# A change to a kernel

A Trainium2 kernel in Tile for eight cores. Each change is traced through the code before it is run; then its result is given, and at the end why.

## The inputs

From the reference program:

~~~python
D_MODEL = 1024
BATCH = 1
SEQ = 256
DEPTH = 2
GRID_W = 64
CTX_LEN = 256
HEAD_DIM = 64
D_MIX = D_MODEL
CONV_CH = D_MIX // 4
NA_HEADS = (3 * D_MIX // 8) // HEAD_DIM
NA_DIM = NA_HEADS * HEAD_DIM
SW_HEADS = (D_MIX - CONV_CH - NA_DIM) // HEAD_DIM
SW_KV_HEADS = 2
SW_DIM = SW_HEADS * HEAD_DIM
SW_KV_DIM = SW_KV_HEADS * HEAD_DIM
CONV_WIDTH = 3
NA_WIN_R = 8
NA_WIN_C = 16
NA_QB = 16
NA_KB = NA_QB + NA_WIN_C
SW_RADIUS = 128
SW_BLOCK = 128
ROPE_THETA = 10000.0
D_FF = 2816
N_EXPERTS = 8
TOP_K = 2
D_FF_EXPERT = 3584
N_DENSE = (DEPTH + 1) // 2
N_MOE = DEPTH // 2
EPS = 1e-6
NEG_INF = -1e30
Q_SPLITS = [CONV_CH, 2 * CONV_CH, 3 * CONV_CH, 3 * CONV_CH + NA_DIM]
KV_OFF = 3 * CONV_CH + NA_DIM + SW_DIM
KV_SPLITS = [NA_DIM, 2 * NA_DIM, 2 * NA_DIM + SW_KV_DIM]
KV_WIDTH = 2 * NA_DIM + 2 * SW_KV_DIM
D_IN = KV_OFF + KV_WIDTH
kernel_name = "hybrid_ctxprefix_conv_natten_swa_moe"
_drawn_inputs = setup_float32
def setup_float32(seed: int = 0) -> dict:
    key = jax.random.key(0)
    ks = iter(jax.random.split(key, 24))
    def nrm(shape, scale):
        return jax.random.normal(next(ks), shape, jnp.float32) * scale
    return {
        'x': nrm((BATCH, SEQ, D_MODEL), 1.0),
        'c': nrm((BATCH, D_MODEL), 1.0),
        'ctx': nrm((BATCH, CTX_LEN, D_MODEL), 1.0),
        'c_ctx': nrm((D_MODEL,), 1.0),
        'w_ada': nrm((DEPTH, D_MODEL, 6 * D_MODEL), 0.5 * D_MODEL ** -0.5),
        'b_ada': nrm((DEPTH, 6 * D_MODEL), 0.02),
        'g_norm1': 1.0 + nrm((DEPTH, D_MODEL), 0.02),
        'g_norm2': 1.0 + nrm((DEPTH, D_MODEL), 0.02),
        'w_in': nrm((DEPTH, D_MODEL, D_IN), D_MODEL ** -0.5),
        'conv_w': nrm((DEPTH, CONV_WIDTH, CONV_CH), CONV_WIDTH ** -0.5),
        'na_rpb': nrm((DEPTH, NA_HEADS, 2 * NA_WIN_R - 1, 2 * NA_WIN_C - 1), 0.1),
        'sw_sink': nrm((DEPTH, SW_HEADS), 0.5),
        'g_mix': 1.0 + nrm((DEPTH, D_MIX), 0.02),
        'w_out': nrm((DEPTH, D_MIX, D_MODEL), D_MIX ** -0.5),
        'ffn_w_gate': nrm((N_DENSE, D_MODEL, D_FF), D_MODEL ** -0.5),
        'ffn_w_up': nrm((N_DENSE, D_MODEL, D_FF), D_MODEL ** -0.5),
        'ffn_w_down': nrm((N_DENSE, D_FF, D_MODEL), D_FF ** -0.5),
        'w_router': nrm((N_MOE, D_MODEL, N_EXPERTS), D_MODEL ** -0.5),
        'moe_w_gate': nrm((N_MOE, N_EXPERTS, D_MODEL, D_FF_EXPERT), D_MODEL ** -0.5),
        'moe_w_up': nrm((N_MOE, N_EXPERTS, D_MODEL, D_FF_EXPERT), D_MODEL ** -0.5),
        'moe_w_down': nrm((N_MOE, N_EXPERTS, D_FF_EXPERT, D_MODEL), D_FF_EXPERT ** -0.5),
        'g_final': 1.0 + nrm((D_MODEL,), 0.02),
    }
def setup_float32(seed=0):
    import zlib
    import numpy as np
    out = dict(_drawn_inputs(seed))
    spreads = {}
    factors = {'g_norm1': 3.727,
     'g_norm2': 3.225,
     'na_rpb': 8.0,
     'sw_sink': 8.0,
     'g_mix': 4.162,
     'g_final': 2.737}
    for name, (base, spread) in spreads.items():
        noise = np.random.default_rng([zlib.crc32(name.encode()), seed]).standard_normal(out[name].shape)
        drawn = base * np.exp(spread * noise) if base else spread * noise
        out[name] = __import__('jax').numpy.asarray(drawn.astype(out[name].dtype))
    for name, factor in factors.items():
        out[name] = (out[name] * factor).astype(out[name].dtype)
    return out
def setup_inputs():
    return {k: jnp.asarray(v).astype(jnp.bfloat16) for k, v in setup_float32(0).items()}
~~~

## The kernel

This version passes the check below. Parts that the changes do not touch are left out, as marked.

~~~python
import numpy as np
import ml_dtypes
import concourse.bass as bass
from concourse import mybir
from contextlib import ExitStack
BF = mybir.dt.bfloat16
F16 = mybir.dt.float16
F32 = mybir.dt.float32
I16 = mybir.dt.int16
I32 = mybir.dt.int32
U32 = mybir.dt.uint32
ALU = mybir.AluOpType
# ... lines 13 to 31 left out
def _masks():
    q = np.arange(256)
    cq, ck = (q % 64)[:, None], (q % 64)[None, :]
    cs = np.clip(cq - 8, 0, 48)
# ... lines 36 to 43 left out
def _tables():
    t = np.arange(256)
    inv = (10000.0 ** (-np.arange(16, dtype=np.float32) / 16)).astype(np.float32)
    row = (t // 64).astype(np.float32)[:, None] * inv
# ... lines 48 to 59 left out
def _packed():
    rev = np.zeros((128, 128), np.float32)
    rot = np.zeros((128, 128), np.float32)
    for qq in range(128):
        i, c = qq // 64, qq % 64
        rev[64 * (1 - i) + 63 - c, qq] = 1.0
        if qq % 32 < 16:
            rot[qq + 16, qq] = -1.0
# ... lines 68 to 73 stand in the diff
    out = outs[0]
# ... lines 75 to 80 stand in the diff
        NW = 11
        pp = es.enter_context(tc.psum_pool(name="psum", bufs=1))
        ET = mybir.EngineType
# ... lines 84 to 92 left out
        def big(shape, dt, name):
            return wk.tile(shape, dt, name=name, tag="ring", bufs=NW)
        la = wk.tile([128, 10240], I16, name="la", tag="la", bufs=1)
        la_at = [0]
        def la_tile(cols, dt):
            n = cols * mybir.dt.size(dt) // 2
            v = la[:, la_at[0]:la_at[0] + n]
            la_at[0] += n
            assert la_at[0] <= 10240
            return v if dt == I16 else v.bitcast(dt)
        chunks = []
        DEPTH_DMA = 4
        def bulk(dst, src):
            ins_ = Q.dma_start(out=dst, in_=src)
            if len(chunks) >= DEPTH_DMA:
                tc.add_manual_dep(ins_.ins, chunks[-DEPTH_DMA].ins.name, mybir.DependencyInfo(mybir.DependencyClass.Sync, mybir.DependencyReason.DATA), reason="a short DMA queue in front of the exchanges")
            chunks.append(ins_)
        ccb = cp.tile([128, 2], BF, name="ccb")
        wada = {}
        xt = {}
        Q.dma_start(out=ccb[:, 0:1], in_=ins["c"].rearrange("o p -> p o"))
        S.dma_start(out=ccb[:, 1:2], in_=ins["c_ctx"][:].unsqueeze(1))
        S.preload_act_table_set("natural_log_exp_and_others")
        wada[0, 0] = big([128, 2048], BF, "wada00")
        Q.dma_start(out=wada[0, 0][:], in_=ins["w_ada"][0, :, 0:2048])
        xt[0] = big([128, 2, 1024], BF, "xt0")
        Q.dma_start(out=xt[0][:], in_=ins["x"][0].rearrange("(t p) f -> p t f", p=128))
        pk = cp.tile([128, 512], BF, name="pk")
        Q.dma_start(out=pk[:], in_=d_pk[:, :])
        identb, rev, tri, rot = (pk[:, 128 * i:128 * i + 128] for i in range(4))
        rows1 = cp.tile([96, 128], BF, name="rows1")
        S.dma_start(out=rows1[:], in_=ins["b_ada"].rearrange("l (b c) -> (l b) c", c=128))
        rows2 = cp.tile([40, 128], BF, name="rows2")
        S.dma_start(out=rows2[0:16, :], in_=ins["g_norm1"].rearrange("l (b c) -> (l b) c", c=128))
        S.dma_start(out=rows2[16:32, :], in_=ins["g_norm2"].rearrange("l (b c) -> (l b) c", c=128))
        S.dma_start(out=rows2[32:40, :], in_=ins["g_final"].rearrange("(b c) -> b c", c=128))
        zb = cp.tile([128, 512], BF, name="zb")
        V.memset(zb[:], 0.0)
        epst = cp.tile([128, 1], F32, name="epst")
        V.memset(epst[:], EPS)
        onef = cp.tile([128, 1], F32, name="onef")
        V.memset(onef[:], 1.0)
        onesb = cp.tile([128, 1], BF, name="onesb")
# ... lines 136 to 143 stand in the diff
                T.matmul(wbank[:], lhsT=zb[:, 0:128], rhs=zb[:], start=True, stop=True)
        pid = nc.partition_id()
        s = pid % 2
# ... lines 147 to 149 left out
        s1 = (1 - s).with_bounds(min_val=0, max_val=1)
        cex = cp.tile([128, 2], F32, name="cex")
        S.activation(cex[:], ccb[:], ACT.Exp, scale=-1.0)
        V.tensor_scalar_add(cex[:], cex[:], 1.0)
        V.reciprocal(cex[:], cex[:])
        cact = cp.tile([128, 2], F16, name="cact")
        V.tensor_tensor(out=cact[:], in0=cex[:], in1=ccb[:], op=ALU.mult)
        hA = p * 3 + s * 2
        hB = p * 3 + 1
# ... lines 159 to 165 stand in the diff
                v = flat[bass.ds(off, 1)]
                for j in range(2):
                    ap = bass.AP(tensor=v.tensor, offset=v.offset + 31 * j - 48, ap=[[1, 64], [31, 4], [1, 64]])
                    eng.dma_start(out=f[64 * j:64 * j + 64], in_=ap)
                rpf[l, u] = f
        win = [None, None]
        WQ, WK, WC, WV = 0, 128, 256, 352
        def load_win(l):
            w = win[l] = big([128, 8, 480], BF, f"win{l}")
            src = ins["w_in"][l].rearrange("(k p) c -> p k c", p=128)
            def ld(lo, n, off, mx):
                off = off.with_bounds(min_val=0, max_val=mx)
                if l:
                    bulk(w[:, :, lo:lo + n], src[:, :, bass.ds(off, n)])
                else:
# ... lines 181 to 186 stand in the diff
            ld(WV, 64, 1920 + b * 192 + s * 128 + a * (512 - b * 128 - s * 128), 2496)
            ld(WV + 64, 64, 1984 + b * 192 + a * (448 - b * 128), 2496)
            for j in range(3):
                ld(WC + 32 * j, 32, 256 * j + pid * 32, 256 * j + 224)
            yield
        tab = la_tile(516, F32)
        cos, sin = tab[:, 0:256], tab[:, 256:512]
        f8, fsk, osk = tab[:, 512:513], tab[:, 513:514], tab[:, 514:515]
        mask2 = cp.tile([128, 2, 256], BF, name="mask2")
        xt[1] = big([128, 2, 1024], BF, "xt1")
# ... lines 197 to 205 stand in the diff
            n_coll[0] += 1
            with tc.collective(replica_groups=RG, shared_outs=[dst], sems=1, stream=f"s{n_coll[0]}") as cc:
                (r,) = cc.sems
                if rearrange:
                    inc = cc.remote_dma_broadcast_einops(dst, src, remote_sem=r, rearrange="R p S f -> S p R f")
                else:
                    inc = cc.remote_dma_broadcast_einops(dst, src, remote_sem=r, repeat="R p f -> S p R f")
# ... lines 213 to 220 left out
        def ada_gather(pt, n):
            src = wk.tile([128, 2 * n], F32, name="adasrc", tag="adasrc", bufs=1)
# ... lines 223 to 247 left out
        G.dma_start(out=gmc[:], in_=ins["g_mix"][:, bass.ds(pid * 32, 32)].rearrange("l c -> c l"))
        G.dma_start(out=wrt[:], in_=ins["w_router"][0].rearrange("(k p) e -> p k e", p=128))
# ... lines 250 to 262 left out
        ident = cp.tile([128, 128], F16, name="ident")
        identf = cp.tile([128, 128], F32, name="identf")
# ... lines 265 to 268 left out
        xres = {st: cp.tile([128, 256], F32, name=f"xres{st}") for st in range(2)}
        xTp = {}
        aall = cp.tile([128, 8, 2], F32, name="aall")
        def rstd(ssum_ap, n, inv_n, nm):
            ln = wk.tile([128, n], F32, name="ln" + nm, tag="rst_l", bufs=3)
            S.activation(ln[:], ssum_ap, ACT.Ln, scale=inv_n, bias=epst[:])
            r = wk.tile([128, n], F32, name="r" + nm, tag=f"rst_r{n}", bufs=4)
            S.activation(r[:], ln[:], ACT.Exp, scale=-0.5)
            return r, ln
        def sumsq_v(st):
            V.tensor_tensor_reduce(out=junk2, in0=xt[st][:, 0, :], in1=xt[st][:, 0, :], scale=1.0, scalar=0.0, op0=ALU.mult, op1=ALU.add, accum_out=ssx[:, st, 0:1])
        def sumsq_s(st):
# ... lines 281 to 301 stand in the diff
            yy[st] = y
        def own_residual(st):
            pt = pst()
            for t in range(2):
                T.matmul(pt[:, t * 128:(t + 1) * 128], lhsT=xt[st][:, t, bass.ds(pid * 128, 128)], rhs=identb, start=True, stop=True)
            V.tensor_copy(xres[st][:], pt[:, 0:256])
# ... lines 308 to 310 left out
        def split(r, n, nm):
            hl = wk.tile([128, 2, n], BF, name="hl" + nm, tag=f"hl{n}", bufs=2)
            V.tensor_copy(hl[:, 0, :], r)
            V.tensor_tensor(out=hl[:, 1, :], in0=r, in1=hl[:, 0, :], op=ALU.subtract)
            return hl
        def bcast(hl, cols, pt):
            for i, c in enumerate(cols):
                for h in range(2):
                    T.matmul(pt[:, i * 128:(i + 1) * 128], lhsT=hl[:, h, c:c + 1].to_broadcast([128, 128]), rhs=identb, start=h == 0, stop=h == 1)
# ... lines 320 to 333 stand in the diff
            S.copy(Rb[st][:], pt[:, 0:256])
# ... lines 335 to 341 stand in the diff
        def shift_rows(l, j, w_ap, n):
            pt = mm()
            for k in range(8):
                T.matmul(pt[0:64, 0:n], lhsT=shz[l, j][:, k, :], rhs=w_ap[:, k, :], start=k == 0, stop=k == 7)
            br = la_tile(n, F16)
            S.copy(br[0:64, :], pt[0:64, 0:n])
            return br
        brow = {}
        bias = {}
# ... lines 351 to 357 stand in the diff
                T.matmul(pt[:, 0:256], lhsT=rev, rhs=rpf[l, u][:].rearrange("p r c -> p (r c)"), start=True, stop=True)
# ... lines 359 to 365 stand in the diff
            kT[l] = wk.tile([128, 512], F16, name=f"kT{l}", tag="kT", bufs=1)
            vv[l] = wk.tile([128, 4, 128], F16, name=f"vv{l}", tag="vv", bufs=1)
        def proj(l, st, c0, M):
            pt = mm()
            for k in range(8):
                T.matmul(pt[0:M, 0:256], lhsT=win[l][:, k, c0:c0 + M], rhs=yy[st][:, k, 0:256], start=k == 0, stop=l == 0 and k == 7)
            return pt
# ... lines 373 to 375 left out
        def proj_v(l, st):
            pv = mm()
# ... lines 378 to 384 left out
        def put_v(l, st, pv):
            if l == 0:
                S.copy(vv[l][:, 2 * st:2 * st + 2, :], pv[:, 0:256].rearrange("p (t c) -> p t c", t=2))
            else:
                for t in range(2):
                    S.activation(vv[l][:, 2 * st + t, :], pv[:, t * 128:(t + 1) * 128], ACT.Copy, scale=rcol[st][:, t:t + 1])
# ... lines 391 to 401 left out
        def rope_sum(q16, pr, outs_):
            t1 = wk.tile([128, 256], F32, name="rt1", tag="rt1", bufs=1)
            V.tensor_tensor(out=t1[:], in0=q16[:], in1=cos, op=ALU.mult)
            t2 = wk.tile([128, 256], F32, name="rt2", tag="rt2", bufs=1)
# ... lines 406 to 412 left out
        def conv_in(l, st, pc):
            e = wk.tile([32, 2, 256], F32, name="cvx", tag=f"snd{st}", bufs=1)
            S.copy(e[:, 0, :], pc[64:96, 0:256])
            S.copy(e[:, 1, :], pc[32:64, 0:256])
            if l:
                for j in (0, 0, 1):
                    G.tensor_tensor(out=e[:, j, :], in0=e[:, j, :], in1=Rb[st][0:32, :], op=ALU.mult)
            u = ucv[st]
            V.tensor_tensor(out=u[:, 1:257], in0=pc[0:32, 0:256], in1=e[:, 0, :], op=ALU.mult)
            return pc, u, e
        def conv_taps(l, st, pc, u, e):
# ... lines 424 to 426 left out
            V.tensor_tensor(out=y[:], in0=pc[0:32, 256:512], in1=e[:, 1, :], op=ALU.mult)
            return y
        def conv_out(l, y, pay, po):
            for hh in range(2):
                S.activation(pay[64 + 32 * hh:96 + 32 * hh, 128:256], y[:, 128 * hh:128 * hh + 128], ACT.Copy, scale=gmcf[:, l:l + 1])
            sq = wk.tile([32, 256], BF, name="cvsq", tag="cvsq", bufs=1)
# ... lines 433 to 439 stand in the diff
        def mixer(l, st, qo, conv, fill):
            nk = 4 if st == 0 else 2
# ... lines 442 to 444 left out
            payi = wk.tile([128, 264], I16, name="pay", tag=f"pay{st}", bufs=1)
            pay = payi[:].bitcast(F16)
            po = pss()
# ... lines 448 to 453 left out
            def soft(u):
                negm = wk.tile([128, 1], F32, name="negm", tag="negm", bufs=4)
                V.tensor_tensor_reduce(out=spt[u][:, c0:512], in0=pS[u][:, 0:W], in1=bias[l, u] if st == 0 else zb[:, 0:256],
                                       scale=-0.125, scalar=nsink[:, u // 2, l:l + 1], op0=ALU.add, op1=ALU.min, accum_out=negm[:])
# ... lines 458 to 471 left out
            def values(u):
                for kt in range(nk):
                    T.matmul(po[rows[u], qc[u]], lhsT=vv[l][:, (kt if st == 0 else 2 + kt), rows[u]], rhs=PT[u][:, kt * 128:(kt + 1) * 128], start=kt == 0, stop=kt == nk - 1)
# ... lines 475 to 477 left out
            soft(1)
            fill()
# ... lines 480 to 492 stand in the diff
            g_ = gm[:, l:l + 1]
            sq = wk.tile([128, 256], BF, name="asq", tag="asq", bufs=2)
            S.activation(sq[0:64, :], po[0:64, 0:256], ACT.Square)
            V.tensor_scalar_mul(pay[0:64, 0:256], po[0:64, 0:256], g_[0:64])
            fill()
# ... lines 498 to 500 left out
            T.matmul(po[:, 257:258], lhsT=sq[0:64, 128:256], rhs=onesb[0:64, :], start=True, stop=True)
            T.matmul(po[:, 256:257], lhsT=sq[:, 0:128], rhs=onesb[:], start=True, stop=True)
            p32 = payi[:, 256:264].bitcast(F32)
            V.tensor_copy(p32[:, 2:4], po[:, 258:260])
            V.tensor_copy(p32[:, bass.ds(s1, 1)], po[:, 257:258])
            V.tensor_copy(p32[:, bass.ds(s, 1)], po[:, 256:257])
# ... lines 507 to 524 stand in the diff
            V.tensor_copy(gcol[:], colsT[:].rearrange("p (g k) -> p g k", k=8)[:, :, bass.ds(pid, 1)].rearrange("p g o -> p (g o)"))
        def own_ada(l, j0, j1):
            V.tensor_copy(adao[l][:, j0:j1, :],
                          ada[l][:].rearrange("p (j f) t -> p j f t", j=6)[:, j0:j1, bass.ds(pid, 1), :].rearrange("p j o t -> p j (o t)"))
# ... lines 529 to 532 left out
        def outproj(l, st, mx, fill):
            w = wout[l]
            sv = mx[:, :, 256:264].bitcast(F32)
            ms = wk.tile([128, 3, 2], F32, name="ms", tag="ms", bufs=2)
            V.tensor_reduce(ms[:, 0, :], sv[:, :, 2:4].rearrange("p r c -> p c r"), axis=AX.X, op=ALU.add)
            V.tensor_reduce(ms[:, 1:3, :], sv[:, :, 0:2].rearrange("p (g q) c -> p g c q", g=2), axis=AX.X, op=ALU.add)
            r, _ = rstd(ms[:].rearrange("p g c -> p (g c)"), 6, 1.0 / 384, "o")
            hl = split(r[:], 6, "o")
            m16 = mx[:].bitcast(F16)
            res = []
# ... lines 543 to 549 stand in the diff
            bcast(hl, range(4), p1)
            S.copy(R[:, 0:512], p1[:])
            for g in range(2):
                po = mm()
                for blk in range(2):
                    for i in range(4):
# ... lines 556 to 578 stand in the diff
            sq = wk.tile([128, 256], BF, name="xsq", tag="xsq", bufs=2)
            S.activation(sq[:], xres[st][:], ACT.Square)
            V.tensor_scalar_mul(y[:, 0:256], xres[st][:], acol)
            pt = pst()
            for t in range(2):
                T.matmul(pt[:, t:t + 1], lhsT=sq[:, t * 128:(t + 1) * 128], rhs=onesb[:], start=True, stop=True)
            V.tensor_copy(yi[:, 256:260].bitcast(F32), pt[:, 0:2])
            yai = wk.tile([128, 8, 260], I16, name="yall", tag=f"yall{st}", bufs=1)
            gather(yai[:], yi[:])
            yy[st] = yai[:].bitcast(F16)
            return yai
# ... lines 590 to 601 left out
        class Ffn:
# ... lines 603 to 605 left out
            def gate_up(self, m):
                st = self.st
                r0 = 32 * st
                M = 128 if m < 2 else 96
# ... lines 610 to 618 left out
                R = Rb[st]
                g_ = wk.tile([128, 256], F32, name="fgn", tag="fgn", bufs=2)
                V.tensor_tensor(out=g_[0:M, :], in0=pg[0:M, 0:256], in1=R[0:M, :], op=ALU.mult)
                e_ = wk.tile([128, 256], F32, name="fex", tag="fex", bufs=2)
# ... lines 623 to 627 left out
            def down(self):
                st = self.st
                snd = wk.tile([128, 8, 256], F16, name="snd", tag=f"snd{st}", bufs=1)
                for f2 in range(4):
                    pd = mm()
                    for ff in range(2):
                        f = 2 * f2 + ff
                        for m in range(3):
                            M = 128 if m < 2 else 96
# ... lines 637 to 645 left out
            def reduce(self):
                st = self.st
                pa = mm()
                for r in range(8):
                    T.matmul(pa[:, 0:256], lhsT=ident[:], rhs=self.rcv[:, r, :], start=r == 0, stop=r == 7)
# ... lines 651 to 672 stand in the diff
            if j < 2:
                gu = big([128, 4, 896], BF, f"gu{j}")
                for c0, nm in ((0, "moe_w_gate"), (448, "moe_w_up")):
                    src = ins[nm][0, e].rearrange("(k p) f -> p k f", p=128)
                    for h in range(2):
                        bulk(gu[:, 2 * h:2 * h + 2, c0:c0 + 448], src[:, 4 * j + 2 * h:4 * j + 2 * h + 2, :])
                ew[e, j] = gu
            else:
                wd = big([128, 3, 1024], BF, "wd")
                src = ins["moe_w_down"][0, e]
# ... lines 683 to 686 left out
        def load_pieces(q0, q1):
            for q in range(q0, min(q1, 24)):
                load_piece(q)
        def small(shape, nm, dt=F32):
# ... lines 691 to 693 left out
        route = Route()
        def route_consts():
# ... lines 696 to 701 left out
            hl = split(ada[1][:, 24:32, 0], 8, "sh")
# ... lines 703 to 712 left out
            route.sw = cp.tile([128, 8], F32, name="swr")
# ... lines 714 to 717 left out
        def send_tok(diag, extra, nm):
# ... lines 719 to 738 left out
            R, _ = rstd(st[:, :, extra], 2, 1.0 / 1024, nm)
            return ya[:].bitcast(F16), st, R
        def receive_tokens():
            ya, st, R = route.ya, route.st, route.R
# ... lines 743 to 751 left out
            V.tensor_copy(ixf[:], ix[:, :, 0:2])
            e1, e2 = small([128, 2, 8], "e1"), small([128, 2, 8], "e2")
# ... lines 754 to 770 stand in the diff
            V.tensor_copy(cnt[0:1, 8:16], pq[0:1, 8:16])
            lp = small([128, 2, 8], "lp")
            V.scalar_tensor_tensor(lp[:].rearrange("p t e -> p (t e)"), in0=pq[:, 16:32], scalar=1.0,
                                   in1=sl[:, :, 0:8], op0=ALU.add, op1=ALU.mult)
            base = small([128, 8], "bs")
            V.tensor_copy(base[:], pq[:, 8:16])
# ... lines 777 to 783 left out
        def gates():
# ... lines 785 to 789 left out
            t1 = small([128, 2], "gt1")
# ... lines 791 to 794 left out
        def combine_matrix():
# ... lines 796 to 798 left out
            sj = small([128, 2, 2], "sj")
            for j, e_ in ((0, route.e1), (1, route.e2)):
                m_ = small([128, 2, 8], f"sjm{j}")
                V.tensor_tensor(out=m_[:], in0=ap_[:], in1=e_[:], op=ALU.mult)
                V.tensor_reduce(sj[:, j, :], m_[:], axis=AX.X, op=ALU.add)
            sg = wk.tile([128, 4, 256], F16, name="sg", tag="mx0", bufs=1)
# ... lines 805 to 812 stand in the diff
                for t in range(2):
                    T.matmul(pt[:, t * 128:(t + 1) * 128], lhsT=gt[:, t, j * 128:(j + 1) * 128], rhs=ident[:], start=True, stop=True)
                V.tensor_copy(sg[:, j, :], pt[:, 0:256])
            route.sg = sg
# ... lines 817 to 822 left out
        def experts():
            PE_, AC_, DV_ = mybir.EngineType.PE, mybir.EngineType.Activation, mybir.EngineType.DVE
# ... lines 825 to 835 left out
            def prep(e):
                n = nc.values_load(route.cnt[0:1, e:e + 1], engines=[PE_, AC_], min_val=1, max_val=256, skip_runtime_bounds_check_because=why)
                base = nc.values_load(route.cnt[0:1, 8 + e:9 + e], engines=[AC_, DV_], min_val=256 if e == 7 else 0, max_val=512, skip_runtime_bounds_check_because=whyb)
# ... lines 839 to 843 left out
                regs[e] = (r1, a1, a2, base)
            def gather_e(e):
# ... lines 846 to 852 stand in the diff
                    for kk in range(2):
                        k = 2 * k2 + kk
                        for t in range(2):
                            T.matmul(P[:, kk, :].shape_from_register(r1), lhsT=route.h2t[:, t, k, :], rhs=oh[:, t, :].shape_from_register(r1), start=t == 0, stop=t == 1)
                    S.activation(hg[:, 2 * k2:2 * k2 + 2, :].shape_from_register(a2), P.shape_from_register(a2), ACT.Copy)
            def gate_up(e):
                r1, a1, a2, _ = regs[e]
                gu = (ew[e, 0], ew[e, 1])
                hg, act, s_ = hgs[e % 2], act2[e % 2], sact[e % 2]
                Ps = [b_[:].rearrange("p (a c) -> p a c", a=2) for b_ in banks[0:4]]
                where = [(0, 0), (0, 1), (1, 0), (1, 1), (2, 0), (2, 1), (3, 0)]
                for u, (bk, half) in enumerate(where):
                    for k in range(8):
                        T.matmul(Ps[bk][:, half, :].shape_from_register(r1), lhsT=gu[k // 4][:, k % 4, u * 128:u * 128 + 128], rhs=hg[:, k, :].shape_from_register(r1), start=k == 0, stop=k == 7)
                    if u == 1:
                        S.activation(s_[64:128, 0:2, :].shape_from_register(a2), Ps[0][0:64].shape_from_register(a2), ACT.Silu)
                        S.activation(s_[0:64, 1:3, :].shape_from_register(a2), Ps[0][64:128].shape_from_register(a2), ACT.Silu)
                    if u == 3:
                        S.activation(s_[64:128, 2:4, :].shape_from_register(a2), Ps[1][0:64].shape_from_register(a2), ACT.Silu)
                        S.activation(s_[0:64, 3, :].shape_from_register(a1), Ps[1][64:128, 0, :].shape_from_register(a1), ACT.Silu)
                        V.tensor_tensor(out=act[0:64, 3, :], in0=Ps[1][64:128, 1, :], in1=s_[64:128, 0, :], op=ALU.mult)
                    if u == 5:
                        V.tensor_tensor(out=act[:, 0:2, :], in0=Ps[2], in1=s_[:, 1:3, :], op=ALU.mult)
                    if u == 6:
                        V.tensor_tensor(out=act[:, 2, :], in0=Ps[3][:, 0, :], in1=s_[:, 3, :], op=ALU.mult)
            def down(e):
                r1, a1, a2, base = regs[e]
# ... lines 880 to 909 left out
        def finish():
# ... lines 911 to 922 left out
            ya, _, R = send_tok(route.dgf[:], 0, "f")
# ... lines 924 to 927 left out
        def filler(*work):
            todo = list(work)
            def fill(n=1):
                for _ in range(n):
                    if todo:
                        todo.pop(0)()
            fill.rest = lambda: fill(len(todo))
            return fill
# ... lines 936 to 942 stand in the diff
        T.matmul(bps2[:, 0:40], lhsT=rows2[:], rhs=identb[0:40, 0:40], start=True, stop=True)
# ... lines 944 to 991 stand in the diff
            for dst, sl in q_outs(hold["q"]):
                V.tensor_copy(dst, pq[:, sl])
        def ctx_c():
            hold["c"] = conv_in(0, 1, proj(0, 1, WC, 96))
        def ada01():
# ... lines 997 to 1007 stand in the diff
                bulk(wada[1, i][:, 1536 * h:1536 * h + 1536], ins["w_ada"][1, :, 3072 * i + 1536 * h:3072 * i + 1536 * h + 1536])
# ... lines 1009 to 1018 stand in the diff
            own_cols()
            own_ada(0, 2, 6)
            hold["a20"] = a_own(0, 4, 2, "a20")
        def brows_g():
# ... lines 1023 to 1066 stand in the diff
        pq_ = proj(1, 0, WQ, 128)
        norm_rows(0, hlx)
        close(1, 0, WK, 128, pk_)
        close(1, 0, WQ, 128, pq_)
        qk = rope_in(1, pk_)
        qq_ = rope_in(1, pq_)
        pv = proj_v(1, 0)
# ... lines 1074 to 1077 left out
        yc = send_norm(1, a11[:, 1:2])
        prq = rope_rot(qq_)
        qx = q_tile(0)
        rope_sum(qq_, prq, q_outs(qx))
        pcx = proj(1, 0, WC, 96)
        close(1, 0, WC, 96, pcx)
        cvx = conv_in(1, 0, pcx)
        make_bias(1)
        route_consts()
        dummy(6)
        hlc = norm_cols(1, yc, "c1")
        pkc = proj(1, 1, WK, 128)
        norm_rows(1, hlc)
        close(1, 1, WK, 128, pkc)
# ... lines 1092 to 1103 stand in the diff
        dummy(6)
        receive_tokens()
        gates()
        experts()
        finish()
~~~

## The check

Each version is built for the chip and then run in the instruction-level simulator with its race detector on. The run must end, and the outputs must be finite and agree with the reference within bounds. A version can fail by a data race, a semaphore race, a deadlock, NaN or inf, wrong values, a read of memory that it has not written, or a refusal by the build. The simulator fills memory that was never written with NaN and refuses most reads of bytes that still belong to an earlier tile. Tile gives a tile its slot at its first write; tiles of one tag take their slots in the order in which the code first writes them, while other ready work may be reordered; a deadlock over slots is found when the kernel is built. The race detector takes semaphore waits and drains, with what follows from them, as order. Queue order serves between TensorE's matmuls and transposes, except in the row-tile case below; on another engine it does not order a compute instruction's write after an earlier compute instruction's read, whatever the distance. It also counts as data races, when nothing orders them, two engines on one PSUM bank and 32-partition quadrant, reads included; two matmuls from different row tiles of one tiling mode into one bank and quadrant; and two Pool instructions in which different Q7 cores both read or both write the same 16 partitions, the cores being counted from each operand's start partition. A wait on an engine's compute instruction covers its earlier compute instructions. Most reads of SBUF or PSUM bytes last written under another tensor's name are refused, padding included.

## Change 1, to the kernel above

~~~diff
--- before.py
+++ after.py
@@ -68,6 +68,12 @@
         else:
             rot[qq - 16, qq] = 1.0
     return np.concatenate([np.eye(128), rev, np.triu(np.ones((128, 128)), 1), rot], axis=1).astype(ml_dtypes.bfloat16)
+def _moe_consts():
+    row = np.concatenate([np.arange(512).astype(np.float16).view(np.int16),
+                          np.arange(1, 257).astype(ml_dtypes.bfloat16).view(np.int16),
+                          np.ones(128, ml_dtypes.bfloat16).view(np.int16),
+                          np.tile(np.arange(8), 2).astype(np.float32).view(np.int16)])
+    return np.tile(row, (128, 1))
 def kernel(tc, ins, outs):
     nc = tc.nc
     V, S, G, T, Q = nc.vector, nc.scalar, nc.gpsimd, nc.tensor, nc.sync
@@ -75,6 +81,7 @@
     d_pk = nc.inline_tensor(_packed(), name="c_pk")
     d_tab = nc.inline_tensor(_tables(), name="c_tab")
     d_mask = nc.inline_tensor(_masks(), name="c_mask")
+    d_moe = nc.inline_tensor(_moe_consts(), name="c_moe")
     with ExitStack() as es:
         cp = es.enter_context(tc.sbuf_pool(name="const", bufs=1))
         wk = es.enter_context(tc.sbuf_pool(name="work", bufs=2))
@@ -136,8 +143,13 @@
         V.memset(onesb[:], 1.0)
         ones15 = cp.tile([128, 1], BF, name="ones15")
         V.memset(ones15[:], 1.5)
-        rmsz = cp.tile([128, 2, 64], F32, name="rmsz")
-        V.memset(rmsz[:], 0.0)
+        wout = [cp.tile([128, 8, 128], BF, name=f"wout{l}") for l in range(2)]
+        wcv = cp.tile([128, 8, 2, 128], BF, name="wcv")
+        V.memset(wcv[64:128], 0.0)
+        NT = 4
+        wd3 = [cp.tile([128, 1024], BF, name=f"wd3{i}") for i in range(NT)]
+        for t_ in wd3:
+            V.memset(t_[64:128, :], 0.0)
         wbank = ps("w", 1)
         def dummy(n):
             for _ in range(n):
@@ -159,7 +171,7 @@
         rpf = {}
         def load_rpb(l, eng):
             for u, (h, blk) in enumerate(((hA, s), (hA, s1), (hB, s))):
-                f = wk.tile([128, 4, 64], BF, name=f"rpf{l}{u}", tag=f"rpf{u}", bufs=1)
+                f = wk.tile([128, 4, 64], BF, name=f"rpf{l}{u}", tag=f"rpf{l}{u}", bufs=1)
                 h6 = (h - a * 6).with_bounds(min_val=0, max_val=5)
                 off = (h6 * 465 + (6 - 2 * blk) * 31).with_bounds(min_val=0, max_val=5 * 465 + 6 * 31)
                 flat = ins["na_rpb"][l].rearrange("h r c -> (h r c)")
@@ -181,6 +193,7 @@
                     Q.dma_start(out=w[:, :, lo:lo + n], in_=src[:, :, bass.ds(off, n)])
             ld(WK, 64, 1536 + b * 192 + s * 128 + a * (768 - b * 128 - s * 128), 2368)
             ld(WK + 64, 64, 1600 + b * 192 + a * (704 - b * 128), 2368)
+            yield
             ld(WQ, 64, 768 + p * 192 + s * 128, 1472)
             ld(WQ + 64, 64, 832 + p * 192, 1472)
             yield
@@ -197,9 +210,10 @@
         w0 = load_win(0)
         next(w0)
         Q.dma_start(out=xt[1][:], in_=ins["ctx"][0].rearrange("(t p) f -> p t f", p=128))
+        next(w0)
         Q.dma_start(out=tab, in_=d_tab[bass.ds(a, 1)].rearrange("o p c -> p (o c)"))
+        Q.dma_start(out=mask2[:], in_=d_mask[bass.ds((a * 2 + s).with_bounds(min_val=0, max_val=3), 1)].rearrange("o p (u t) -> p (o u) t", u=2))
         next(w0)
-        Q.dma_start(out=mask2[:], in_=d_mask[bass.ds((a * 2 + s).with_bounds(min_val=0, max_val=3), 1)].rearrange("o p (u t) -> p (o u) t", u=2))
         load_rpb(0, G)
         n_coll = [0]
         def gather(dst, src, rearrange=False):
@@ -281,21 +295,23 @@
             S.activation(junk, xt[st][:, 1, :], ACT.Square, accum_out=ssx[:, st, 1:2])
         def first_diag(st):
             r, _ = rstd(ssx[:, st, :], 2, 1.0 / 1024, f"f{st}")
-            d = wk.tile([128, 2, 128], F16, name="fdg", tag="fdg", bufs=2)
-            for t in range(2):
-                V.tensor_scalar_mul(d[:, t, :], ident[:], r[:, t:t + 1])
+            d = wk.tile([128, 2, 2, 128], F16, name="fdg", tag="fdg", bufs=1)
+            for t in range(2):
+                V.tensor_scalar_mul(d[:, t, 0, :], ident[:], r[:, t:t + 1])
+                V.scalar_tensor_tensor(d[:, t, 1, :], in0=ident[:], scalar=r[:, t:t + 1], in1=d[:, t, 0, :], op0=ALU.mult, op1=ALU.subtract)
             return d
         def transposes(st, d):
             xTp[st] = [mm() for _ in range(4)]
             for k in range(8):
                 for t in range(2):
-                    T.matmul(xTp[st][k // 2][:, (k % 2) * 256 + t * 128:(k % 2) * 256 + t * 128 + 128], lhsT=xt[st][:, t, k * 128:(k + 1) * 128], rhs=d[:, t, :], start=True, stop=True)
-        def modulate_first(st):
+                    for h in range(2):
+                        T.matmul(xTp[st][k // 2][:, (k % 2) * 256 + t * 128:(k % 2) * 256 + t * 128 + 128], lhsT=xt[st][:, t, k * 128:(k + 1) * 128], rhs=d[:, t, h, :], start=h == 0, stop=h == 1)
+        def modulate_first(st, on_act=(1, 3, 5, 7)):
             yi = wk.tile([128, 8, 260], I16, name="yfirst", tag=f"yall{st}", bufs=1)
             y = yi[:].bitcast(F16)
             for k in range(8):
                 src = xTp[st][k // 2][:, (k % 2) * 256:(k % 2) * 256 + 256]
-                if k % 2:
+                if k in on_act:
                     S.activation(y[:, k, 0:256], src, ACT.Identity, scale=aall[:, k, st:st + 1], bias=ada[0][:, k, st:st + 1])
                 else:
                     V.tensor_scalar(y[:, k, 0:256], in0=src, scalar1=aall[:, k, st:st + 1], scalar2=ada[0][:, k, st:st + 1], op0=ALU.mult, op1=ALU.add)
@@ -320,14 +336,18 @@
         def norm_cols(st, yai, nm):
             ssum = wk.tile([128, 2], F32, name="ssum", tag="ssum", bufs=2)
             V.tensor_reduce(ssum[:], yai[:, :, 256:260].bitcast(F32).rearrange("p r c -> p c r"), axis=AX.X, op=ALU.add)
-            r, ln = rstd(ssum[:], 2, 1.0 / 1024, nm)
-            S.activation(rmsz[:, :, 32 * st], ln[:], ACT.Exp, scale=0.5)
+            ln = wk.tile([128, 2], F32, name="ln" + nm, tag="rst_l", bufs=3)
+            S.activation(ln[:], ssum[:], ACT.Ln, scale=1.0 / 1024, bias=epst[:])
+            r = wk.tile([128, 4], F32, name="r" + nm, tag="rst_r4", bufs=4)
+            S.activation(r[:, 0:2], ln[:], ACT.Exp, scale=-0.5)
+            S.activation(r[:, 2:4], ln[:], ACT.Exp, scale=0.5)
             rcol[st] = r
-            return split(r[:], 2, "n")
+            return split(r[:], 4, "n")
         def norm_rows(st, hl):
             pt = pst()
             for t in range(2):
-                T.matmul(pt[32 * st:32 * st + 1, 256 + t * 128:256 + (t + 1) * 128], lhsT=rmsz[:, t, 32 * st:32 * st + 1], rhs=identf[:], start=True, stop=True)
+                for h in range(2):
+                    T.matmul(pt[32 * st:32 * st + 1, 256 + t * 128:256 + (t + 1) * 128], lhsT=hl[:, h, 2 + t:3 + t], rhs=identb, start=h == 0, stop=h == 1)
             bcast(hl, (0, 1), pt)
             S.copy(row16[st][32 * st:32 * st + 1, :], pt[32 * st:32 * st + 1, 256:512])
             Rb[st] = wk.tile([128, 256], F32, name="Rb", tag=f"Rb{st}", bufs=1)
@@ -335,7 +355,7 @@
         shz = {}
         for l, j in ((0, 3), (1, 0)):
             shz[l, j] = la_tile(512, F16).rearrange("p (k c) -> p k c", k=8)
-            G.memset(shz[l, j], 0.0)
+            V.memset(shz[l, j], 0.0)
         def set_shift(l, j):
             for st in range(2):
                 V.tensor_copy(shz[l, j][:, :, 32 * st], ada[l][:, 8 * j:8 * j + 8, st])
@@ -351,7 +371,7 @@
         for u in range(3):
             for l in range(2):
                 bias[l, u] = la_tile(512, BF) if l == 0 else bias[0, u]
-            G.memset(bias[0, u][:, 256:512], 0.0)
+            V.memset(bias[0, u][:, 256:512], 0.0)
         def make_bias(l):
             for u, half in ((0, 0), (1, 1), (2, 0)):
                 pt = pst()
@@ -359,7 +379,7 @@
                 V.scalar_tensor_tensor(bias[l, u][:, 0:256], in0=pt[:, 0:256], scalar=f8, in1=mask2[:, half, :], op0=ALU.mult, op1=ALU.add)
         ucv = [cp.tile([32, 258], F16, name=f"ucv{st}") for st in range(2)]
         for st in range(2):
-            G.memset(ucv[st][:], 0.0)
+            V.memset(ucv[st][:], 0.0)
         kT = {}
         vv = {}
         def kv_tiles(l):
@@ -433,7 +453,7 @@
             S.activation(sq[:], y[:], ACT.Square)
             for t in range(2):
                 T.matmul(po[:, 258 + t:259 + t], lhsT=sq[:, t * 128:(t + 1) * 128], rhs=ones15[0:32, :], start=True, stop=True)
-        spt = [cp.tile([128, 516], F32, name=f"sp{u}") for u in range(3)]
+        spt = [la_tile(516, F32) for u in range(3)]
         def set_sinks(l):
             for u in range(3):
                 V.tensor_copy(spt[u][:, 512:513], nsink[:, u // 2, l:l + 1])
@@ -480,13 +500,11 @@
             diag(0)
             turn(0)
             soft(2)
-            fill()
             y = conv_taps(l, st, *conv())
             diag(1)
             turn(1)
             conv_out(l, y, pay, po)
             values(0)
-            fill()
             diag(2)
             turn(2)
             values(1)
@@ -507,18 +525,16 @@
             mx = wk.tile([128, 8, 264], I16, name="mx", tag=f"mx{st}", bufs=1)
             gather(mx[:], payi[:])
             return mx
-        wout = [None, None]
         def load_wout(l):
-            w = wout[l] = big([128, 8, 3, 128], BF, f"wout{l}")
-            G.memset(w[:, :, 1:3, :], 0.0)
+            w = wout[l]
             src = ins["w_out"][l]
             hv = src[256:1024, :].rearrange("(g h c) f -> c g h f", h=3, c=64)
             for ss in range(2):
-                bulk(w[0:64, ss::2, 0, :], hv[:, :, 2 * ss, :])
-                bulk(w[64:128, ss::2, 0, :], hv[:, :, 1, :])
-            yield
+                bulk(w[0:64, ss::2, :], hv[:, :, 2 * ss, :])
+                bulk(w[64:128, ss::2, :], hv[:, :, 1, :])
+        def load_wcv(l):
             for hh in range(2):
-                bulk(w[64 + 32 * hh:96 + 32 * hh, :, 1 + hh, :], src[0:256, :].rearrange("(r c) f -> c r f", c=32))
+                bulk(wcv[64 + 32 * hh:96 + 32 * hh, :, hh, :], ins["w_out"][l, 0:256, :].rearrange("(r c) f -> c r f", c=32))
         adao = [cp.tile([128, 6, 2], F32, name=f"adao{l}") for l in range(2)]
         gcol = cp.tile([128, 5], F32, name="gcol")
         def own_cols():
@@ -543,7 +559,7 @@
             pc = mm()
             for half in range(2):
                 for rr in range(8):
-                    T.matmul(pc[:, half * 128:half * 128 + 128], lhsT=w[:, rr, 1 + half, :], rhs=m16[:, rr, 128:256], start=rr == 0, stop=rr == 7)
+                    T.matmul(pc[:, half * 128:half * 128 + 128], lhsT=wcv[64:128, rr, half, :], rhs=m16[64:128, rr, 128:256], start=rr == 0, stop=rr == 7)
             res.append(pc)
             R = wk.tile([128, 768], F32, name="R", tag="R", bufs=1)
             p1 = pst()
@@ -556,23 +572,20 @@
                         rr = 4 * g + i
                         K = 128 if rr % 2 == blk else 64
                         cs = slice(0, 128) if rr % 2 == blk else slice(128, 256)
-                        T.matmul(po[:, blk * 128:blk * 128 + 128], lhsT=w[0:K, rr, 0, :], rhs=m16[0:K, rr, cs], start=i == 0, stop=i == 3)
+                        T.matmul(po[:, blk * 128:blk * 128 + 128], lhsT=w[0:K, rr, :], rhs=m16[0:K, rr, cs], start=i == 0, stop=i == 3)
                 res.append(po)
                 if g == 0:
                     p2 = pst()
                     bcast(hl, range(4, 6), p2)
                     S.copy(R[:, 512:768], p2[:, 0:256])
             fill()
-            acc = wk.tile([128, 256], F32, name="oacc", tag="oacc", bufs=1)
-            t1 = wk.tile([128, 256], F32, name="ot1", tag="ot1", bufs=2)
             g1 = adao[l][:, 2, st:st + 1]
-            V.tensor_tensor(out=acc[:], in0=res[0][:, 0:256], in1=R[:, 0:256], op=ALU.mult)
-            V.tensor_tensor(out=t1[:], in0=res[1][:, 0:256], in1=R[:, 256:512], op=ALU.mult)
-            V.tensor_tensor(out=acc[:], in0=acc[:], in1=t1[:], op=ALU.add)
-            V.scalar_tensor_tensor(acc[:], in0=acc[:], scalar=g1, in1=xres[st][:], op0=ALU.mult, op1=ALU.add)
-            t2 = wk.tile([128, 256], F32, name="ot2", tag="ot1", bufs=2)
-            V.tensor_tensor(out=t2[:], in0=res[2][:, 0:256], in1=R[:, 512:768], op=ALU.mult)
-            V.scalar_tensor_tensor(xres[st][:], in0=t2[:], scalar=g1, in1=acc[:], op0=ALU.mult, op1=ALU.add)
+            m_ = [wk.tile([128, 256], F32, name=f"om{i}", tag=("fgn", "fgn", "fex")[i], bufs=2) for i in range(3)]
+            for i in range(3):
+                V.tensor_tensor(out=m_[i][:], in0=res[i][:, 0:256], in1=R[:, 256 * i:256 * i + 256], op=ALU.mult)
+            V.tensor_tensor(out=m_[0][:], in0=m_[0][:], in1=m_[1][:], op=ALU.add)
+            V.scalar_tensor_tensor(xres[st][:], in0=m_[2][:], scalar=g1, in1=xres[st][:], op0=ALU.mult, op1=ALU.add)
+            V.scalar_tensor_tensor(xres[st][:], in0=m_[0][:], scalar=g1, in1=xres[st][:], op0=ALU.mult, op1=ALU.add)
         def send_norm(st, acol):
             yi = wk.tile([128, 260], I16, name="ysrc", tag=f"ysrc{st}", bufs=1)
             y = yi[:].bitcast(F16)
@@ -651,22 +664,11 @@
                 t = wk.tile([128, 256], F32, name="ffr", tag="ffr", bufs=1)
                 V.tensor_tensor(out=t[:], in0=pa[:, 0:256], in1=Rb[st][:], op=ALU.mult)
                 V.scalar_tensor_tensor(xres[st][:], in0=t[:], scalar=adao[0][:, 5, st:st + 1], in1=xres[st][:], op0=ALU.mult, op1=ALU.add)
-        iota0 = cp.tile([128, 512], F16, name="iota0")
-        iota1 = cp.tile([128, 256], BF, name="iota1")
-        iota8 = cp.tile([128, 2, 8], F32, name="iota8")
-        onesq = cp.tile([128, 128], BF, name="onesq")
-        NT = 4
-        wd3 = [cp.tile([128, 1024], BF, name=f"wd3{i}") for i in range(NT)]
-        def moe_consts():
-            iota_i = wk.tile([128, 512], I32, name="iota_i", tag="mx1", bufs=1)
-            G.iota(iota_i[:], pattern=[[1, 512]], base=0, channel_multiplier=0)
-            G.tensor_copy(iota0[:], iota_i[:])
-            G.tensor_scalar_add(iota1[:], iota_i[:, 0:256], 1.0)
-            for t in range(2):
-                G.tensor_copy(iota8[:, t, :], iota_i[:, 0:8])
-            G.memset(onesq[:], 1.0)
-            for t_ in wd3:
-                G.memset(t_[:], 0.0)
+        moec = cp.tile([128, 928], I16, name="moec")
+        iota0 = moec[:, 0:512].bitcast(F16)
+        iota1 = moec[:, 512:768].bitcast(BF)
+        onesq = moec[:, 768:896].bitcast(BF)
+        iota8 = moec[:, 896:928].bitcast(F32).rearrange("p (t e) -> p t e", t=2)
         ew = {}
         def load_piece(q):
             e, j = divmod(q, 3)
@@ -754,17 +756,17 @@
             l1, l2 = small([128, 2, 8], "l1"), small([128, 2, 8], "l2")
             sl = small([128, 2, 16], "sl", BF)
             ib = [ixf[:, :, j:j + 1].to_broadcast([128, 2, 8]) for j in range(2)]
-            V.tensor_tensor(out=e1[:], in0=iota8[:], in1=ib[0], op=ALU.is_equal)
-            V.tensor_tensor(out=e2[:], in0=iota8[:], in1=ib[1], op=ALU.is_equal)
+            V.tensor_tensor(out=e1[:], in0=iota8, in1=ib[0], op=ALU.is_equal)
+            V.tensor_tensor(out=e2[:], in0=iota8, in1=ib[1], op=ALU.is_equal)
             V.tensor_tensor(out=sl[:, :, 0:8], in0=e1[:], in1=e2[:], op=ALU.add)
-            V.tensor_tensor(out=l1[:], in0=iota8[:], in1=ib[0], op=ALU.is_gt)
-            V.tensor_tensor(out=l2[:], in0=iota8[:], in1=ib[1], op=ALU.is_gt)
+            V.tensor_tensor(out=l1[:], in0=iota8, in1=ib[0], op=ALU.is_gt)
+            V.tensor_tensor(out=l2[:], in0=iota8, in1=ib[1], op=ALU.is_gt)
             V.tensor_tensor(out=sl[:, :, 8:16], in0=l1[:], in1=l2[:], op=ALU.add)
             pq = pst()
             for t in range(2):
-                T.matmul(pq[:, 0:16], lhsT=onesq[:], rhs=sl[:, t, :], start=t == 0, stop=t == 1)
+                T.matmul(pq[:, 0:16], lhsT=onesq, rhs=sl[:, t, :], start=t == 0, stop=t == 1)
             T.matmul(pq[:, 16:24], lhsT=tri, rhs=sl[:, 0, 0:8], start=True, stop=True)
-            T.matmul(pq[:, 24:32], lhsT=onesq[:], rhs=sl[:, 0, 0:8], start=True, stop=False)
+            T.matmul(pq[:, 24:32], lhsT=onesq, rhs=sl[:, 0, 0:8], start=True, stop=False)
             T.matmul(pq[:, 24:32], lhsT=tri, rhs=sl[:, 1, 0:8], start=False, stop=True)
             cnt = small([1, 16], "cnt", I32)
             V.tensor_scalar(cnt[0:1, 0:8], in0=pq[0:1, 0:8], scalar1=1.0, scalar2=None, op0=ALU.max)
@@ -805,8 +807,8 @@
             gt = wk.tile([128, 2, 512], F16, name="gtm", tag="mx1", bufs=1)
             gu_ = wk.tile([128, 512], F16, name="gtu", tag="R", bufs=1)
             for t in range(2):
-                V.tensor_scalar(gt[:, t, :], in0=iota0[:], scalar1=sj[:, 0, t:t + 1], scalar2=g[:, 0, t:t + 1], op0=ALU.is_equal, op1=ALU.mult)
-                V.tensor_scalar(gu_[:], in0=iota0[:], scalar1=sj[:, 1, t:t + 1], scalar2=g[:, 1, t:t + 1], op0=ALU.is_equal, op1=ALU.mult)
+                V.tensor_scalar(gt[:, t, :], in0=iota0, scalar1=sj[:, 0, t:t + 1], scalar2=g[:, 0, t:t + 1], op0=ALU.is_equal, op1=ALU.mult)
+                V.tensor_scalar(gu_[:], in0=iota0, scalar1=sj[:, 1, t:t + 1], scalar2=g[:, 1, t:t + 1], op0=ALU.is_equal, op1=ALU.mult)
                 V.tensor_tensor(out=gt[:, t, :], in0=gt[:, t, :], in1=gu_[:], op=ALU.add)
             for j in range(4):
                 pt = pst()
@@ -846,7 +848,7 @@
                 r1, a1, a2, _ = regs[e]
                 oh = wk.tile([128, 2, 256], BF, name="oh", tag="P", bufs=3)
                 for t in range(2):
-                    V.tensor_scalar(oh[:, t, :], in0=iota1[:], scalar1=route.lp[:, t, e:e + 1], scalar2=None, op0=ALU.is_equal)
+                    V.tensor_scalar(oh[:, t, :], in0=iota1, scalar1=route.lp[:, t, e:e + 1], scalar2=None, op0=ALU.is_equal)
                 hg = hgs[e % 2]
                 for k2 in range(4):
                     P = pst()[:].rearrange("p (a c) -> p a c", a=2)
@@ -936,7 +938,7 @@
         def nothing(n=1):
             pass
         kv_tiles(0)
-        dummy(5)
+        dummy(4)
         bps = pst()
         T.matmul(bps[:, 0:96], lhsT=rows1[:], rhs=identb[0:96, 0:96], start=True, stop=True)
         bps2 = pst()
@@ -944,48 +946,47 @@
         sumsq_s(0)
         sumsq_v(0)
         V.tensor_copy(ident[:], identb)
-        d = first_diag(0)
         V.tensor_copy(badaT[:], bps[:, 0:96])
         V.tensor_copy(colsT[:], bps2[:, 0:40])
-        V.tensor_copy(identf[:], identb)
-        dummy(2)
+        d = first_diag(0)
+        dummy(3)
         transposes(0, d)
         ada_recv(0, 0, 16, d00)
         V.scalar_tensor_tensor(aall[:], in0=ada[0][:, 8:16, :], scalar=1.0, in1=colsT[:, 0:8].unsqueeze(2).to_broadcast([128, 8, 2]), op0=ALU.add, op1=ALU.mult)
         modulate_first(0)
-        dummy(2)
         pk_ = proj(0, 0, WK, 128)
         qk = rope_in(0, pk_)
-        pq_ = proj(0, 0, WQ, 128)
         sumsq_s(1)
         sumsq_v(1)
+        pq_ = proj(0, 0, WQ, 128)
         prk = rope_rot(qk)
+        d = first_diag(1)
         qq_ = rope_in(0, pq_)
         pv = proj_v(0, 0)
         prq = rope_rot(qq_)
+        pcx = proj(0, 0, WC, 96)
+        put_v(0, 0, pv)
         rope_sum(qk, prk, [(kT[0][:, 0:256], slice(0, 256))])
-        d = first_diag(1)
-        put_v(0, 0, pv)
         transposes(1, d)
+        cvx = conv_in(0, 0, pcx)
         qx = q_tile(0)
         rope_sum(qq_, prq, q_outs(qx))
-        modulate_first(1)
+        modulate_first(1, (0, 1, 3, 5, 7))
         make_bias(0)
         set_sinks(0)
         pkc = proj(0, 1, WK, 128)
         S.copy(kT[0][:, 256:512], pkc[:, 0:256])
-        wo = load_wout(0)
-        next(wo)
+        load_wout(0)
+        load_wcv(0)
         for i in range(2):
             wada[0, 1 + i] = big([128, 2048], BF, f"wada0{1 + i}")
             for h in range(2):
                 bulk(wada[0, 1 + i][:, 1024 * h:1024 * h + 1024], ins["w_ada"][0, :, 2048 * (1 + i) + 1024 * h:2048 * (1 + i) + 1024 * h + 1024])
-        next(wo, None)
         load_ffn()
+        bulk(moec[:], d_moe[:, :])
         hold = {}
-        def v_and_conv_x():
+        def v_ctx():
             put_v(0, 1, proj_v(0, 1))
-            hold["cx"] = conv_in(0, 0, proj(0, 0, WC, 96))
         def ctx_q():
             pq = proj(0, 1, WQ, 128)
             hold["q"] = q_tile(1)
@@ -997,11 +998,14 @@
             pt = mm()
             ada_mm(pt, 16, 0, 32, lambda i: (wada[0, i // 16], (i % 16) * 128))
             hold["d01"] = ada_gather(pt, 32)
-        fill = filler(v_and_conv_x, ctx_q)
-        mxx = mixer(0, 0, qx, lambda: hold["cx"], fill)
+        fill = filler(v_ctx)
+        mxx = mixer(0, 0, qx, lambda: cvx, fill)
+        ctx_q()
+        ctx_c()
         ada01()
         own_residual(0)
         own_residual(1)
+        V.tensor_copy(identf[:], identb)
         for i in range(2):
             wada[1, i] = big([128, 3072], BF, f"wada1{i}")
             for h in range(2):
@@ -1009,10 +1013,10 @@
         w1 = load_win(1)
         next(w1)
         next(w1)
-        wo = load_wout(1)
-        next(wo)
-        next(wo, None)
-        load_pieces(0, 1)
+        next(w1)
+        load_rpb(1, Q)
+        load_wout(1)
+        load_pieces(0, 3)
         def after_ada01():
             ada_recv(0, 16, 48, hold["d01"])
             set_shift(0, 3)
@@ -1023,44 +1027,43 @@
             brow["g"] = shift_rows(0, 3, fw["g"], 352)
         def brows_u():
             brow["u"] = shift_rows(0, 3, fw["u"], 352)
-        fill = filler(ctx_c, nothing, after_ada01, brows_g, brows_u)
+        fill = filler(after_ada01, brows_g)
         mxc = mixer(0, 1, hold["q"], lambda: hold["c"], fill)
-        fill.rest()
         set_sinks(1)
-        load_rpb(1, G)
-        moe_consts()
         def ada1():
             pt = mm()
             ada_mm(pt, 0, 0, 48, lambda i: (wada[1, i // 24], (i % 24) * 128))
             hold["d1"] = ada_gather(pt, 48)
+        load_pieces(3, 5)
         outproj(0, 0, mxx, nothing)
         yx = send_norm(0, hold["a20"][:, 0:1])
-        dummy(6)
-        outproj(0, 1, mxc, nothing)
-        yc = send_norm(1, hold["a20"][:, 1:2])
-        load_pieces(1, 4)
-        ada1()
+        brows_u()
+        dummy(3)
         hlx = norm_cols(0, yx, "x2")
         fx = Ffn(0, hlx)
         fx.gate_up(0)
+        outproj(0, 1, mxc, nothing)
+        yc = send_norm(1, hold["a20"][:, 1:2])
+        load_wcv(1)
         fx.gate_up(1)
         fx.gate_up(2)
         hlc = norm_cols(1, yc, "c2")
         fc = Ffn(1, hlc)
         fc.gate_up(0)
         fx.down()
+        fc.gate_up(1)
+        ada1()
+        fc.gate_up(2)
+        load_pieces(5, 7)
+        fx.reduce()
         ada_recv(1, 0, 48, hold["d1"])
         set_shift(1, 0)
         own_ada(1, 0, 6)
         a11 = a_own(1, 1, 1, "a11")
-        fc.gate_up(1)
-        fc.gate_up(2)
-        load_pieces(4, 6)
-        brow[1] = shift_rows(1, 0, win[1], 480)
-        fx.reduce()
         yx = send_norm(0, a11[:, 0:1])
         fc.down()
-        load_pieces(6, 9)
+        load_pieces(7, 10)
+        brow[1] = shift_rows(1, 0, win[1], 480)
         kv_tiles(1)
         hlx = norm_cols(0, yx, "x1")
         pk_ = proj(1, 0, WK, 128)
@@ -1092,12 +1095,11 @@
         V.tensor_tensor(out=kT[1][:, 256:512], in0=pkc[:, 0:256], in1=Rb[1][:], op=ALU.mult)
         pvc = proj_v(1, 1)
         put_v(1, 1, pvc)
-        load_pieces(9, 10)
+        load_pieces(10, 11)
         fill = filler(lambda: dummy(3), lambda: dummy(2), lambda: dummy(2), lambda: dummy(2))
         mxx = mixer(1, 0, qx, lambda: cvx, fill)
         dummy(14)
         outproj(1, 0, mxx, nothing)
-        load_pieces(10, 11)
         dummy(6)
         route.ya, route.st, route.R = send_tok(route.da[:], 8, "m")
         expert_banks()
~~~

### Trace

1. Hunks in order.
 - `_moe_consts` and `d_moe`: one int16 row holding four constants, replicated over 128 partitions.
 - `rmsz` is dropped. `wout` (two const tiles `[128,8,128]`), `wcv` and `wd3` move to the top, with V memsets on partitions 64:128 of `wcv` and `wd3`.
 - `rpf` gets tag `rpf{l}{u}`. `load_win` gains a yield. The mask load moves.
 - `first_diag` and `transposes` become a two-term F16 split with `fdg` bufs=1. `modulate_first` gains `on_act`.
 - `norm_cols` and `norm_rows` carry the rms in `r[:, 2:4]` and through `hl`.
 - The G memsets of `shz`, `bias` and `ucv` go to V.
 - `spt` moves into `la`. Two `fill()` calls are removed.
 - `load_wout` splits into `load_wout` and `load_wcv`. `outproj` uses K=64 conv matmuls and the tags `fgn`/`fex`.
 - `moec` replaces the Pool iotas.
 - The main sequence is reordered (conv, ctx, pieces, ada1, `identf`).

2. `moec` layout. The row is 512 + 256 + 128 + 16 floats seen as 32 int16 = 928, equal to the tile width. The views are 0:512 F16, 512:768 BF, 768:896 BF and 896:928 F32. The last starts at byte 1792, a multiple of 4, as element alignment requires. Values up to 511 are exact in fp16 and up to 256 in bf16. `iota1` runs 1..256, as `G.tensor_scalar_add(..., 1.0)` gave. `bulk(moec[:], d_moe[:, :])` is traced long before `receive_tokens()`, under the same tile name. This closes.

3. `wcv`. Could a row be read unwritten? The memset covers 64:128. The DMAs write rows 64..95 for hh=0 and 96..127 for hh=1, each at column block hh. The matmul reads `wcv[64:128, rr, half, :]` against `m16[64:128, rr, 128:256]`. `conv_out` puts token half hh on rows 64+32hh..95+32hh, so for half=0 rows 96..127 meet zeros, and for half=1 rows 64..95 do. The dropped rows 0:64 met zeros in the old weight. The product is the same. Partitions 0:64 of `wcv` are never read.

4. Row tiles. Do the conv matmuls (K=64 from partition 64) share a bank with K=64 matmuls from partition 0? `pc = mm()` receives only the conv matmuls. Each `po = mm()` receives K=128 and K=64-from-0 matmuls, and `pc` stays live until the V multiply of `res[0]`. A later tile in that bank waits for that V read. No two row tiles of one mode meet in a bank.

5. `wout`. `w[0:64, ss::2, :]` for ss=0,1 covers all eight rr, and so does `w[64:128, ss::2, :]`, so the tile is fully written without a memset. Layers 0 and 1 have separate tiles. `wcv` is shared: `load_wcv(1)` is traced after `outproj(0,1)`, so the write waits for its matmuls, and it is before `outproj(1,0)`. Good.

6. `wd3`. The expert slice is 448 = 3*128 + 64 rows, so the short tile holds 64 rows, and 64:128 are zeroed before any piece loads. Pieces 0 to 2 now load early, after those memsets. The `wd3` load and the matmuls on it are among the lines left out.

7. Generators. `load_win` yields after WK, after WQ and after WV/WC. `w0` gets three `next`, `w1` gets three. All loads are issued.

8. The split diagonal. d0 = f16(ident*r) and d1 = ident*r − d0. For each (k,t) the matmuls h=0 (start) then h=1 add on the same 128 columns, with no other start between them, so `first_mm` clearing the bank's bits hurts no open group. The Trainium skill's PSUM page makes interleaved groups the hazard; here they are sequential. `fdg` bufs=1: `first_diag(1)` is traced after `transposes(0, d)`, so its wait is met by earlier matmuls.

9. `norm_rows`. `r` has four columns: rstd for t=0,1 in 0:2 and rms for t=0,1 in 2:4. `hl[:, h, 2+t:3+t]` picks the rms column, hi then lo. The output is one row at partition 32*st, and lhsT and rhs are both BF. Groups for t=0 and t=1 finish before `bcast` starts on columns 0:256. `bcast(hl, (0, 1), pt)` still takes rstd. Tag `rst_r4` bufs=4 has four uses from `norm_cols` (x2, c2, x1, c1). `rcol` uses columns 0:2 only. `hl4` bufs=2: x2, c2, x1, c1 alternate, and each is consumed before its second successor. Closed.

10. `identf` is now copied after `own_residual(1)`. Its printed early reader, `norm_rows`, no longer uses it. Whether `ada_recv` reads it stands in left-out lines (223 to 247), so nothing is concluded.

11. `la` columns. Printed users: tab 1032, `shz` 1024, bias 1536, brow 352+352+480 = 1184, `spt` 3*1032 = 3096; together 7872 of 10240. Other users, perhaps `junk`, are left out; 2368 remain. All printed counts are even, so the F32 views are aligned. The whole total cannot be formed.

12. SBUF growth. Added: `wout` 4096, `wcv` 4096, `rpf` 1536 bytes per partition. Removed: `spt` 6192, `ot1` 2048, `rmsz` 512. Net is +976 before small padded tiles of a few dozen bytes each. The iota constants trade 1856 for 1856; `fdg` stays at 1024. The limit's remainder is not printed, but growth is only about 1,000 bytes.

13. Ring of 11. First writes: wada00, xt0, win0, xt1, wada01, wada02, three FFN tiles (taken from gate, up, down), wada10, wada11, win1, then pieces. win1 is the 12th and takes a place freed by `wada00`. Pieces 0,1,2 need win0, wada01, wada02: last reads are in `ctx_c()` and `ada01()`, traced before. Pieces 3,4 need xt0 and xt1, read by `own_residual`. Pieces 5,6 follow `fc.gate_up(2)` and `ada1()`, so gate and up are free. Pieces 7..9 follow `fc.down()`. Piece 10 needs win1, whose last read is `proj_v(1, 1)`, just before `load_pieces(10, 11)`. Every wait points backward; no cycle. The count before `experts()` is again 11 pieces.

14. `mm()` slots. `pcx` is now held across `transposes(1, d)`, which wants four. Can that lock? If only three were free, the fourth tile would wait for `xTp[1][0]`, read by `modulate_first(1)` at k=0,1; that needs only the k=0,1 matmuls and `aall`. `conv_in` and `rope_sum` on V need nothing from the transposes. The wait ends. In the mixer, the conv tile is held from before the call, as in layer 1's, and `soft(0)` frees a tile for the filler's `proj_v`.

15. Fillers. Printed `fill()` calls left in `mixer`: one after `soft(1)`, one after the `pay` multiply. That is enough for `(after_ada01, brows_g)`. `brows_u()` is called before `fx.gate_up(0)`. `hold["q"]` and `hold["c"]` are set before `mixer(0, 1, ...)`. `hold["a20"]` comes from `after_ada01`.

16. `outproj` arithmetic. om0, om1 take the two `fgn` slots and om2 one `fex`. x + g·om2 + g·(om0+om1) equals the old sum. Each multiply has one PSUM input and one SBUF input, which is legal. In `outproj(0,1)`, between `fx.gate_up(0)` and `(1)`, the previous `fgn` readers are already traced.

17. `ada1` is moved after `fx.down()`, and its receive follows `fx.reduce()`. `ada_recv`, `own_ada` and `a_own` precede `send_norm(0, a11...)`. `brow[1]` follows `set_shift(1, 0)`. `load_rpb(1, Q)` writes its own tags, so no mask or bias read is disturbed. Every core issues the gathers in the same order.

18. Weighing. No printed line gives a fault. The riskiest new access is the half-height conv matmul on `wcv[64:128]`, closed by the memset on 64:128 and by `pc` having its own bank. Residual risk lies in the unprinted `la` users and unprinted readers of `identf`. The forecast is a pass.

Verdict before the run: it passes the check (chance of passing: 77 in 100).

### Result

The version passed the check.

## Why change 1 passed

A near version read memory that it had not written, or went out of bounds:

~~~text
concourse.bass_interp.WorkerFailure: Worker process crashed during simulation: 1 (exit code 1), 2 (exit code 1), 3 (exit code 1), 4 (exit code 1), 6 (exit code 1), 8 (exit code 1)
Worker 1 raised RuntimeError: Attempt to read data for sbuf tensor win1_703 (id: 116) accessed memory that's potentially conflicting with
- wada00_110 (line 101, id: 8)
(The other workers' errors are in this exception's `raised`, and on stderr.)
~~~

From that version to this one:

~~~diff
--- before.py
+++ after.py
@@ -1014,4 +1014,5 @@
         next(w1)
         next(w1)
+        next(w1)
         load_rpb(1, Q)
         load_wout(1)
~~~

`load_win`, a generator with two yields before, now has three. The added `yield` after the two `ld(WK...)` calls means that the third `next` is what issues `ld(WV, 64, ...)`, `ld(WV + 64, 64, ...)` and the three `ld(WC + 32 * j, 32, ...)`. Those fill columns 256 to 479 of the 480. The passing version calls `next(w1)` three times, so all of `win1` is written before use, just as three `next(w0)` calls fill `win0`.

The near version has one `next(w1)` fewer. The tile gets its slot at the first WK load, but columns 256 to 479 are never loaded. `win1` is the twelfth ring tile if the unprinted FFN load takes three slots. With `NW = 11` it then inherits the bytes of `wada00`, the tile that the message names. The refused reader is likely `shift_rows(1, 0, win[1], 480)`, the first traced read of all 480 columns; the message names tensors, not the instruction. The check's text and the message give the rule that bytes of an earlier tile may not be read; the count of yields comes from the code. On a chip those columns would hold leftover bytes instead of weights and feed the layer-1 V and conv projections (not run): stale `w_ada` values for k = 0 to 3, and for k = 4 to 7, which lie past the 4096 bytes per partition of `wada00`, whatever was there before.

The trace in hindsight. The forecast was right. Step 7 decided the point that the near run tests: "`w1` gets three. All loads are issued." Step 13 placed `win1` in the slot freed by `wada00`, which the message bears out. Step 18 ranked the `wcv[64:128]` matmul as riskiest and did not mention the generator. Steps 10, 11, 13 and 14 rested on left-out lines: readers of `identf`, other `la` users, the FFN's three ring tiles, and the number of `mm()` slots. For this check the pass settles that no early read of `identf` failed, that `la` fits, and that no slot deadlock arises. It does not confirm the imagined case of three free `mm()` slots.

To carry over. When a change adds a `yield` to a loader generator, count the yields against the `next` calls of every caller, and name which columns the last `next` loads and who reads them.
